# A change to a kernel

A Trainium2 kernel in raw Bass. Each change is traced through the code before it is run; then its result is given, and at the end why.

## The inputs

From the reference program:

~~~python
D_MODEL = 1024
BATCH = 1
SEQ = 256
DEPTH = 1
LRU_WIDTH = 1024
LRU_HEADS = 16
LRU_HEAD_DIM = LRU_WIDTH // LRU_HEADS
LRU_CONV = 4
LRU_C = 8.0
HYENA_WIDTH = 1024
HYENA_ORDER = 2
HYENA_CONV = 3
FILTER_EMB = 33
FILTER_BANDS = (FILTER_EMB - 1) // 2
FILTER_HIDDEN = 64
DECAY_FAST = 0.3
DECAY_SLOW = 1.5
DECAY_TARGET = 1e-2
N_BRANCHES = 2
IN_COLS = 2 * LRU_WIDTH + (HYENA_ORDER + 1) * HYENA_WIDTH + N_BRANCHES * D_MODEL
N_EXPERTS = 16
CAPACITY_FACTOR = 2
D_FF_EXPERT = 2 * D_MODEL
EPS = 1e-6
DEPTH_2 = 2
CHUNK = 64
N_MEM = 256
HEAD_DIM = 64
A_HEADS = 6
A_WIDTH = A_HEADS * HEAD_DIM
A_DECAY_LORA = 32
A_ICLR_LORA = 32
A_VRES_LORA = 32
A_GATE_LORA = 64
A_GN_EPS = 64e-5
A_PROJ = 3 * A_WIDTH + A_DECAY_LORA + A_ICLR_LORA + A_GATE_LORA
B_HEADS = 6
B_WIDTH = B_HEADS * HEAD_DIM
B_PREV_CHUNKS = 8
B_BAND = (B_PREV_CHUNKS + 1) * CHUNK
REL_MAX = 256
N_REL = CHUNK - 1 + REL_MAX + 1
C_GROUPS = 4
C_GROUP_DIM = 64
C_WIDTH = C_GROUPS * C_GROUP_DIM
X_HEADS = 4
def setup_inputs(seed=0):
    out = dict(first_inputs(seed))
    for name, value in second_inputs(seed + 1).items():
        if name != "x":
            out[name + "_2"] = value
    return out
def setup_inputs(seed=0):
    import zlib
    import numpy as np
    out = dict(_drawn_inputs(seed))
    spreads = {}
    factors = {'g_mix': 3.905,
     'lru_b_r': 8.0,
     'lru_b_i': 8.0,
     'conv_b_b': 8.0,
     'filt_b1': 5.806,
     'filt_b2': 2.816,
     'filt_freq': 8.0,
     'g_ffn': 3.399,
     'g_final': 4.459,
     'a_k_k_2': 8.0,
     'a_gn_b_2': 6.207,
     'b_q_gain_2': 5.756,
     'b_k_gain_2': 5.164,
     'norm_cross_2': 4.269,
     'norm_mem_2': 2.908,
     'x_q_gain_2': 4.378,
     'x_k_gain_2': 4.433}
    for name, (base, spread) in spreads.items():
        noise = np.random.default_rng([zlib.crc32(name.encode()), seed]).standard_normal(out[name].shape)
        drawn = base * np.exp(spread * noise) if base else spread * noise
        out[name] = __import__('jax').numpy.asarray(drawn.astype(out[name].dtype))
    for name, factor in factors.items():
        out[name] = (out[name] * factor).astype(out[name].dtype)
    return out
~~~

## The kernel

This version passes the check below. Parts that the changes do not touch are left out, as marked.

~~~python
import math
from contextlib import ExitStack
import numpy as np
import concourse.bass as bass
from concourse import mybir
F32 = mybir.dt.float32
F32R = mybir.dt.float32r
ALU = mybir.AluOpType
ACT = mybir.ActivationFunctionType
AXX = mybir.AxisListType.X
P = 128
T = 256
TT = T // P
D = 1024
KD = D // P
SLOT = 2048
RING = 4
ERING = 16
ESLOTS = 24
PAIR = 2 * ESLOTS
EXPERTS, CAP, FE = 16, 32, 2048
# ... lines 22 to 50 left out
def constant_columns():
    cols, at = {}, 0
    for n, c in (("ident", 128), ("ones", 128), ("bones", 128), ("low16", 64), ("up16", 64),
# ... lines 54 to 58 left out
def constants():
# ... lines 60 to 65 left out
    put("ident", np.eye(P))
# ... lines 67 to 105 left out
    for part, first, count in (("a_x", 0, 4), ("hy_v", 8, 4), ("hy_x1", 12, 4), ("hy_x2", 16, 4),
                               ("a_gate", 4, 4), ("gates", 20, 8)):
        plan += [(part, i, "w_in", first + i) for i in range(count)]
    for part in ("w_a_out", "w_b_out", "w_o"):
        plan += [(part, i, part, i) for i in range(4)]
    moe = len(plan)
    after = []
# ... lines 113 to 152 left out
    for part, count, reader in (("a_x", 4, "dve"), ("hy_v", 4, "dve"), ("hy_x1", 4, "dve"), ("hy_x2", 4, "dve"),
                                ("a_gate", 4, "act"), ("gates", 8, "act"),
                                ("w_a_out", 4, "dve"), ("w_b_out", 4, "dve"), ("w_o", 4, "dve")):
# ... lines 156 to 165 left out
        for part, count, reader in (("mix_in", 11, "dve"), ("state", STATES, "dve"), ("mix_rows", 4, "dve"),
                                    ("x_q", 4, "dve"), ("x_rows", 4, "dve")):
# ... lines 168 to 182 left out
def small_plan():
# ... lines 184 to 187 left out
    for part in ("v", "x1"):
# ... lines 189 to 218 left out
    for i in range(4):
        add("dve", "moe_acc", i)
    for l in range(LAYERS):
# ... lines 222 to 258 left out
        for tt in range(TT):
            for x, r in (("A", "dve"), ("AT", "dve"), ("mean", "dve"), ("P2", "act"), ("P2T", "act"), ("BT", "dve"),
# ... lines 261 to 293 left out
def program(nc, A, out):
    ctx = ExitStack()
    with ctx:
# ... lines 297 to 303 left out
        def S(name):
            if name not in sems:
                sems[name] = ctx.enter_context(nc.semaphore(name))
            return sems[name]
# ... lines 308 to 323 left out
        h_hi, h_lo = h_cut[:, 0, :, :], h_cut[:, 1, :, :]
# ... lines 325 to 328 left out
        psd = [ctx.enter_context(nc.psum_tensor(f"psd{i}", [P, 512], F32)) for i in range(4)]
# ... lines 330 to 341 left out
        ident, ones, bones = cst("ident", P), cst("ones", P), cst("bones", P)
        eps_col = con[:, CCOL["eps"]:CCOL["eps"] + 1]
        gneps_col = con[:, CCOL["gneps"]:CCOL["gneps"] + 1]
        plan, MOE, after = stream_plan()
        AFTER = MOE + EXPERTS * ESLOTS
# ... lines 347 to 355 left out
        assert len(e_ring) == ERING and PAIR % ERING == 0 and EXPERTS % 2 == 0 and MOE % RING == 0
# ... lines 357 to 409 left out
        def tri(bank, n=P):
# ... lines 411 to 414 left out
        def x_made(eng, part, l, i):
            if part in ("moe_acc", "ffn1", "ffn2"):
                XB.was_read(eng, (part, i) if part == "moe_acc" else (part, l, i))
# ... lines 418 to 437 left out
        h_tok, onehot = at(0, TT, D), at(8, TT, EXPERTS, CAP)
        weighted, PT, xs = at(12, TT, 4, CAP), at(13, T), at(14, KD, CAP)
        aff, lg, slots = at(15, TT, 16), at(15.25, TT, 16), at(15.5, TT, 16)
        sg_e, act_e, actT, ye = at(16, 512), at(18, 512), at(20, 4, P), at(22, 2, 512)
# ... lines 442 to 444 left out
        wr = v_first[:, 0, 0:KD * EXPERTS].rearrange("p (k e) -> p k e", k=KD)
# ... lines 446 to 458 left out
        MATS.update({n: [at(72 + 0.75 * (2 * i + p), HP, 64) for p in range(2)] for i, n in enumerate(
            ("A", "AT", "Aoff", "BT", "Q", "P2", "P2T", "P4", "P4T"))})
# ... lines 461 to 495 left out
            return v[:, 4 * half:4 * half + 4, tt * P:(tt + 1) * P]
        block = ctx.enter_context(nc.Block())
        @block.tensor
        def _(pe):
            def done(ins):
                ins.then_inc(x_done, 1)
            def cut(n, **kw):
                j = dense_at[n]
                pe.wait_ge(lo_cut, 2 * j + 1)
                name = list(kw)[0]
                return [w[j % 2][:, :].rearrange(f"p ({name} c) -> p {name} c", **kw) for w in (w_hi, w_lo)]
            def rest_cut(n):
                pe.wait_ge(lo_cut, 2 * dense_at[n] + 2)
            def three(o, w, a, start, stop, **kw):
                for i, (u, v) in enumerate(((0, 0), (0, 1), (1, 0))):
                    mm = pe.matmul(o, w[u], a[:, v, :], start=start and i == 0, stop=stop and i == 2, **kw)
                return mm
            def three_rows(o, a, w, start, stop):
                for i, (u, v) in enumerate(((0, 0), (1, 0), (0, 1))):
                    mm = pe.matmul(o, a[:, u, :], w[v], start=start and i == 0, stop=stop and i == 2)
                return mm
            def pair_cut(n):
                j = dense_at[n]
                pe.wait_ge(lo_cut, 2 * j + 1)
                return [w[j % 2][:, :].rearrange("p (g k c) -> p k g c", g=2, k=4) for w in (w_hi, w_lo)]
            def row_pair(key, slots, banks, a, ready=None, between=None):
                for n, (slot, kh) in enumerate(slots):
                    w = pair_cut(slot)
                    for tt in range(TT):
                        for kk in range(4):
                            k = 4 * kh + kk
                            if (tt, kk) == (0, 2):
                                rest_cut(slot)
                            if ready:
                                ready(tt, k)
                            mm = three_rows(paired(banks[tt][:, :]), a[:, :, k, tt * P:(tt + 1) * P], [v[:, kk, :, :] for v in w],
                                            (n, kk) == (0, 0), (n, kk) == (1, 3))
                        if (n, tt) == (1, 0):
                            mm.then_inc(S("first_rows"), 1)
                        elif tt:
                            mm.then_inc(slots_done, 1)
                        if between:
                            between(n, tt)
# ... lines 539 to 544 stand in the diff
            def rs_row(g):
                b = XB.claim(pe, ("rs_row", g))
                pe.wait_ge(S("rs_made"), SEAMS.index(g) + 1)
                for tt in range(TT):
                    mm = pe.transpose(b[:, tt * P:(tt + 1) * P], rs_spread[:, tt, :], ident)
                done(mm)
            def norm(g):
                b = XB.claim(pe, ("norm", g))
                for n, k in enumerate((0, 1, 4, 5)):
                    if k % 2 == 0:
                        pe.wait_ge(S("first_sums"), n // 2 + 1)
                    mm = pe.matmul(b[:, 0:T], ones, sq[:, k, :], start=(n == 0), stop=(n == 3))
                done(mm)
            def route(i):
                q = NORMS.index("g_ffn")
                s, b = (XB.bank((n,)) if i else XB.claim(pe, (n,)) for n in ("token_sq", "router"))
                pe.wait_ge(sq_ready, 4 * q + i + 1)
                for k in (2 * i, 2 * i + 1):
                    for tt in range(TT):
                        mm = pe.matmul(s[:, tt:tt + 1], router_sq[:, k, tt * P:(tt + 1) * P], ones[:, 0:1],
                                       start=(k + tt == 0), stop=(k == KD - 1), skip_group_check=True)
                if i == 3:
                    done(mm)
                pe.wait_ge(h_ready, 4 * q + i + 1)
                for k in (2 * i, 2 * i + 1):
                    for tt in range(TT):
                        mm = pe.matmul(b[:, tt * 16:tt * 16 + 16], h[:, k, tt * P:(tt + 1) * P], wr[:, k, :],
                                       start=(k + tt == 0), stop=(k == KD - 1), skip_group_check=True)
                if i == 3:
                    done(mm)
            def dense(key, rhs=h_cut, g=None, ready=None, middle=None, after_seam=None, last_turn=None):
                b = m2(DB.claim(pe, key))
                w = cut(slot_of(key), k=KD)
                by_piece = g is not None or ready is not None or after_seam is not None
                tiles = [(m, k) for k in range(KD) for m in range(2)] if by_piece else [
                    (m, k) for m in range(2) for k in range(KD)]
                for m, k in tiles:
                    if g is not None and m == 0 and k % 2 == 0:
                        pe.wait_ge(h_ready, 4 * NORMS.index(g) + k // 2 + 1)
                    if ready and m == 0 and k % 2 == 0:
                        pe.wait_ge(S(ready[0]), ready[1] + k // 2 + 1)
                    if last_turn and (m, k) == (0, 1):
# ... lines 587 to 598 left out
            def ffn(which, l, incoming, outgoing, turns, last_turns):
                g = f"norm_{which}{l}"
                def turn_fa(e):
                    b = DB.claim(pe, (which, l, "tr", e))
                    for tt in range(TT):
                        DB.was_read(pe, (which, l, "gu", e, tt))
                        for i in range(2):
                            mm = pe.transpose(m2(b)[:, i, tt * P:(tt + 1) * P], fa[:, e % 2, tt, i * P:(i + 1) * P], ident)
# ... lines 607 to 660 left out
            def conv_turn(part, i):
                DB.was_read(pe, ("hy_" + part, i))
                b = XB.claim(pe, ("hy_tr", part, i))
                for tt in range(TT):
                    for m in range(2):
                        mm = pe.transpose(b[:, (2 * tt + m) * P:(2 * tt + m + 1) * P],
                                          sq[:, 2 * (i % 2) + m, tt::TT], ident)
# ... lines 668 to 766 left out
            def token_rows(tt):
                for i in range(2):
                    b = XB.claim(pe, ("h_tok", tt, i))
                    for c in range(4):
                        mm = pe.transpose(b[:, c * P:(c + 1) * P], h[:, 4 * i + c, tt * P:(tt + 1) * P], ident)
# ... lines 772 to 776 left out
            for tt in range(TT):
                mm = pe.transpose(psd[2][0:16, tt * P:(tt + 1) * P], aff[:, tt, :], ident)
# ... lines 779 to 784 left out
            for i in range(2):
                b = XB.claim(pe, ("gain_row", i))
                for c in range(4):
                    mm = pe.transpose(b[:, c * P:(c + 1) * P], pc("g_final", 4 * i + c).broadcast_to([P, P]), ident)
                done(mm)
            acc = [XB.claim(pe, ("moe_acc", i)) for i in range(4)]
            def move_x(banks):
                for b in banks:
                    half, tt = divmod(b, 2)
                    for c in range(4):
                        mm = pe.matmul(acc[b][:, c * P:(c + 1) * P], x[:, 4 * half + c, tt * P:(tt + 1) * P], ident,
                                       start=(c == 0), stop=False, skip_group_check=True)
                return mm
            move_x(range(2))
            pe.wait_ge(S("slotT"), 1)
            for tt in range(TT):
                mm = pe.transpose(psd[3][:, tt * 16:tt * 16 + 16], slotT[:, tt * P:(tt + 1) * P], ident[0:16, 0:16])
            mm.then_inc(S("slots_turned"), 1)
            move_x(range(2, 4)).then_inc(S("x_moved"), 1)
            pe.wait_ge(S("mem_rooted"), 1)
            XB.was_read(pe, ("h_tok", 1, 1))
            turn = psd[0][:, :].rearrange("p (b n) -> p b n", b=4)
            def landed(pair, s):
                pe.wait_ge(e_land[s % ERING], pair * (16 * PAIR // ERING) + 16 * (s // ERING + 1))
            def down_rows(s):
                return e_ring[s % ERING].rearrange("p (i c) -> p i c", i=2)
            def expert(pair, e, keys):
                first = e * ESLOTS
                pe.wait_ge(S("onehot"), 1 if e == 0 else 2)
                def gather(ks):
                    for k in ks:
                        for tt in range(TT):
                            mm = pe.matmul(psd[1][:, k * CAP:(k + 1) * CAP], h_tok[:, tt, k * P:(k + 1) * P],
                                           onehot[:, tt, bass.ds(2 * pair + e, 1), :].rearrange("p a c -> p (a c)"),
                                           start=(tt == 0), stop=(tt == 1))
                    mm.then_inc(S("xs_made"), 1)
                def wide(t):
                    s = first + t
                    landed(pair, s)
                    for j in range(4):
                        mm = pe.matmul(psd[t // 8][32 * j:32 * j + 32, :], xs[:, t % 8, :],
                                       e_ring[s % ERING][:, j * 512:(j + 1) * 512], start=(t % 8 == 0), stop=(t % 8 == 7),
                                       skip_group_check=True)
                    mm.then_inc(slots_done, 1)
                gather(range(4))
                pe.wait_ge(S("xs_ready"), 4 * pair + 2 * e + 1)
                for t in range(4):
                    wide(t)
                gather(range(4, KD))
                pe.wait_ge(S("xs_ready"), 4 * pair + 2 * e + 2)
                for t in range(4, 16):
# ... lines 836 to 842 stand in the diff
                                      weighted[:, tt, :, :].rearrange("p j c -> p (j c)"), ident)
                mm.then_inc(S("PT_made"), 1)
                pe.wait_ge(S("actT"), 2 * pair + e + 1)
                pe.wait_ge(S("mem_normed"), 1)
                pe.wait_ge(S("kv_w_landed"), 32 * pair + 16 * e + 16)
                w = kv_w.rearrange("p (k c) -> p k c", k=KD)
                for m in range(2):
                    tile = slice(m * P, (m + 1) * P)
                    for k in range(KD):
                        a, b = (w[:, k, tile], mem_n[e][:, k, :]) if keys else (mem_n[e][:, k, tile], w[:, k, :])
                        mm = pe.matmul(m2(psd[0])[:, m, :], a, b, start=(k == 0), stop=(k == KD - 1))
                mm.then_inc(S("kv_made"), 1)
                for t in range(0, 8, 2):
                    for q in (t, t + 1):
                        landed(pair, first + 16 + q)
                    for half in range(2):
                        for j in range(4):
                            n, kt_ = first + 16 + t + j // 2, 2 * t + j
                            mm = pe.matmul(psd[2 + half][32 * j:32 * j + 32, :],
                                           actT[:, kt_ % 4, 32 * (kt_ // 4):32 * (kt_ // 4) + 32],
                                           down_rows(n)[:, j % 2, half * 512:(half + 1) * 512], start=(t == 0), stop=(t == 6),
                                           skip_group_check=True)
                            if half == 1 and j >= 2:
                                mm.then_inc(slots_done, 1)
                pe.wait_ge(S("PT_ready"), 2 * pair + e + 1)
                if keys:
                    pe.wait_ge(S("k_squared"), 2 * pair + e + 1)
                    for m in range(2):
                        mm = pe.matmul(psd[1][:, 0:T], ones, k_sq[:, m, :], start=(m == 0), stop=(m == 1))
                    mm.then_inc(S("k_summed"), 1)
                pe.wait_ge(S("ye_ready"), 4 * pair + 2 * e + 2)
                for b in range(4):
                    half, tt = divmod(b, 2)
                    pe.matmul(acc[b][:, :], PT[:, tt * P:(tt + 1) * P], ye[:, half, :], start=False, stop=False,
                              skip_group_check=True).then_inc(S("moe_sum"), 1)
                pe.wait_ge(S("kv_read"), 2 * pair + e + 1)
                if keys:
                    pe.wait_ge(S("k_root"), 2 * pair + e + 1)
            for keys in (True, False):
                with pe.Fori(0 if keys else 4, 4 if keys else 8) as pair:
                    for e in range(2):
                        expert(pair, e, keys)
            pe.drain().then_inc(x_done, 4)
            for i in range(3):
                turn_piece("norm_ffn10", "moe_acc", 0, i)
            for l in range(LAYERS):
                ffn("ffn1", l, ("ffn2", l - 1) if l else ("moe_acc", 0), f"norm_mix{l}", (2, 3) if l else (3,), (2,))
# ... lines 890 to 896 left out
                def roots_back(name, spread_):
                    for tt in range(TT):
                        b = tri(XB.claim(pe, (name, l, tt)))
                        for q in range(HP):
                            mm = pe.transpose(b[:, q, :],
                                              spread_[:, tt, 2 * q:2 * q + 2, :].rearrange("p h n -> p (h n)"), ident)
# ... lines 903 to 963 left out
                for tt in range(TT):
                    b = XB.claim(pe, ("av_tr", l, tt))
                    for q in range(HP):
                        mm = pe.transpose(tri(b)[:, q, :], pb[:, 16 + q, tt * P:(tt + 1) * P], ident)
# ... lines 968 to 976 left out
                def prob_back(hd):
                    pe.wait_ge(S("score_exp"), 6 * l + hd + 1)
                    b = XB.claim(pe, ("prob_tr", l, hd))
                    for j in range(3):
                        mm = pe.transpose(tri(b)[:, j, :], prob[:, hd, j * P:(j + 1) * P], ident)
# ... lines 982 to 1004 left out
                for tt in range(TT):
                    b = tri(XB.claim(pe, ("att_share", l, tt)))
                    for q in range(HP):
                        mm = pe.transpose(b[:, q, :], share[:, tt, 2 * q:2 * q + 2, :].rearrange("p h n -> p (h n)"),
                                          ident)
                    done(mm)
                rows = [slice(64 * p, 64 * p + 64) for p in range(2)]
                def turned(tt, names):
                    for x_ in names:
                        src = {"a": al, "b": be, "k": kt, "v": ts[:, 6:9, :]}[x_]
# ... lines 1015 to 1019 left out
                        for q in range(HP):
                            mm = pe.transpose(tri(b)[:, q, :], src[:, q, tt * P:(tt + 1) * P], ident)
# ... lines 1022 to 1052 left out
                def gn_scale(tt):
                    pe.wait_ge(S("gn_spread"), 2 * l + tt + 1)
                    b = tri(XB.claim(pe, ("rs", l, tt)))
                    for q in range(HP):
                        mm = pe.transpose(b[:, q, :], spread[:, 2 * q:2 * q + 2, :].rearrange("p h n -> p (h n)"), ident)
# ... lines 1058 to 1071 left out
                for tt in range(TT):
# ... lines 1073 to 1096 left out
                    pair("A", al, be)
# ... lines 1098 to 1100 left out
                    mats("P2", "AT", mat("A"), wait=after("A", "AT"))
                    mats("P2T", "A", mat("AT"))
# ... lines 1103 to 1256 left out
                for hd in range(4):
                    pe.wait_ge(S("xprob"), 4 * l + hd + 1)
                    b = XB.claim(pe, ("xprob_tr", l, hd))
                    for mt in range(2):
                        for it in range(TT):
                            mm = pe.transpose(m2(b)[:, mt, it * P:(it + 1) * P],
                                              xprob[:, 2 * hd + it, mt * P:(mt + 1) * P], ident)
# ... lines 1264 to 1286 left out
        def _(act):
# ... lines 1288 to 1291 left out
            def cut_weights(j, n, half):
# ... lines 1293 to 1296 left out
                src, hi = ring[n % RING][:, c], w_hi[j % 2][:, c]
                if n in paired_slots:
                    c = slice(half * 512, (half + 1) * 512)
                    src, hi = paired(ring[n % RING][:, :])[:, :, c], paired(w_hi[j % 2][:, :])[:, :, c]
                act.activation(hi, src, ACT.Copy).then_inc(hi_cut, 1)
            cutter = Cutter(act, cut_weights)
            pieces = [0]
            def cut_act(src, hi, ready=None):
# ... lines 1305 to 1309 left out
                copy(hi, src).then_inc(S("act_hi_cut"), 1)
            ffn_pieces = [0]
            def cut_acts(src, hi, pieces_=range(4), mid=None):
                for i in pieces_:
                    two = slice(2 * i, 2 * i + 2)
                    cut_act(src[:, two, :], hi[:, two, :])
                if mid:
                    mid()
            def norm(g, part=None, l=None, src=None, hi=h_hi, each=None, between=None, before_cut=None, mid=None):
                q = NORMS.index(g)
                src = x if src is None else src
                if q:
                    act.wait_ge(h_ready, 4 * q)
                for i in range(4):
# ... lines 1324 to 1327 left out
                    act.activation(sq[:, 2 * i:2 * i + 2, :], src[:, 2 * i:2 * i + 2, :],
# ... lines 1329 to 1359 left out
            def ffn_to_ffn(g, part, l):
                key = after_seam[g][0]
                cutter.upto(SN[key, 0])
                for i in range(2):
                    seam_square(part, l, i)
                    seam_hi(g, i, h_hi)
                cutter.upto(SN[key, 1])
                seam_square(part, l, 2)
                for i in (2, 3):
                    seam_hi(g, i, h_hi)
# ... lines 1370 to 1372 left out
            def ffn_to_mix(g, part, l):
                key = ("mix_in", l)
                cutter.upto(SN[key, 0])
                for i in range(2):
                    seam_square(part, l, i)
                    seam_hi(g, i, h_hi)
                for i in (2, 3):
                    seam_hi(g, i, h_hi)
# ... lines 1381 to 1405 left out
            def cross_to_ffn(g, l):
                key = after_seam[g][0]
                rows_out(g, "x_o", "x_rows", l, SN[key, 0], h_hi)
                for i in (2, 3):
                    cutter.upto(SN[key, 1], i - 2)
                    seam_hi(g, i, h_hi)
# ... lines 1412 to 1446 left out
            for part, dst in (("v", v_tok), ("x1", x1_tok)):
                for i in range(4):
                    cut_ahead(cutter, ("hy_" + part, i))
                    b = x_ready(act, "hy_tr", part, i)
                    read(copy(dst[:, :, i * 256:(i + 1) * 256], b[:, :].rearrange("p (t c) -> p t c", t=TT)))
# ... lines 1452 to 1454 left out
            def lru(d, first, *second):
                if d:
                    act.wait_ge(S("lru_scan"), 1)
                for kind, (dst, bias) in enumerate(((lr, "lru_b_r"), (li, "lru_b_i"))):
                    for i in range(4):
                        b = m2(x_ready(act, "lru", d, kind, i))
                        for m in range(2):
                            c = 2 * i + m
                            ins = act.activation(dst[:, c, :], b[:, m, :], ACT.Sigmoid, bias=pc(bias, 8 * d + c))
# ... lines 1464 to 1491 left out
            cut_acts(le, h_hi)
# ... lines 1493 to 1512 left out
            cut_acts(x2, h_hi)
# ... lines 1514 to 1542 left out
            def expert(pair, e, keys):
# ... lines 1544 to 1562 left out
                    act.dma_start(kv[e, bass.ds(pair, 1), :, :].rearrange("a p c -> (a p) c"),
# ... lines 1564 to 1569 left out
            def from_moe():
                g, key = "norm_ffn10", dense0[0]
                def moe_square(i):
                    act.wait_ge(S("moe_sum"), 4 * (EXPERTS - 1) + i + 1)
                    act.activation(moe_squares[:, i, :], XB.bank(("moe_acc", i))[:, :], ACT.Square,
                                   accum_out=moe_sums[:, i:i + 1]).then_inc(S("moe_squared"), 1)
# ... lines 1576 to 1579 left out
                seam_hi(g, 0, h_hi)
                moe_square(2)
                cutter.upto(SN[key, 1], 0)
                seam_hi(g, 1, h_hi)
                moe_square(3)
                cutter.upto(SN[key, 1])
                for i in (2, 3):
                    seam_hi(g, i, h_hi)
                for i in range(4):
                    seam_square("moe_acc", 0, i)
# ... lines 1590 to 1593 left out
            for l in range(LAYERS):
                if l == 0:
                    from_moe()
                    act.wait_ge(S("kv_stage_free"), 16 + 16 * EXPERTS)
# ... lines 1598 to 1601 left out
                def lora(kind, dst, bias):
                    for i in range(2):
                        b = m2(x_ready(act, "lora", l, kind, i))
                        for m in range(2 if i == 0 else 1):
                            j = 2 * i + m
                            ins = copy(dst[:, j, :], b[:, m, :]) if bias is None else act.activation(
                                dst[:, j, :], b[:, m, :], ACT.Sigmoid, bias=pc(f"{bias}{l}", j))
# ... lines 1609 to 1694 left out
                for tt in range(TT):
                    for name, dst in (("P2", "P2"), ("P2T", "P2T"), ("P4", "P4"), ("P4T", "P4T"), ("P8", "P2"),
# ... lines 1697 to 1701 left out
                        for p in range(2):
# ... lines 1703 to 1706 left out
                            else:
                                read(copy(MATS[dst][p][:, :, :], tri(b, P if name == "WU" else 64)))
                        if tt == 0 and name == "P4T":
                            copy(h_hi[:, 3:8, :], ycat[:, 3:8, :]).then_inc(S("mix_rest_hi"), 1)
# ... lines 1711 to 1718 left out
                def mix_hi(tt):
                    tok = slice(tt * P, (tt + 1) * P)
                    act.wait_ge(S("mix_made"), 2 * l + tt + 1)
                    copy(h_hi[:, 0:3, tok], ycat[:, 0:3, tok]).then_inc(S("mix_hi"), 1)
# ... lines 1723 to 1756 left out
        def _(dve):
# ... lines 1758 to 1763 left out
            def cut_weights(j, n, half):
# ... lines 1765 to 1767 left out
                src, hi, lo = (v[:, c] for v in (ring[n % RING], w_hi[j % 2], w_lo[j % 2]))
                if n in paired_slots:
                    c = slice(half * 512, (half + 1) * 512)
                    src, hi, lo = (paired(v[:, :])[:, :, c] for v in (ring[n % RING], w_hi[j % 2], w_lo[j % 2]))
                tt_(lo, src, hi.bitcast(F32), ALU.subtract).then_inc(lo_cut, 1)
            cutter = Cutter(dve, cut_weights)
            pieces = [0]
            def cut_act(src, hi, lo):
                pieces[0] += 1
                dve.wait_ge(S("act_hi_cut"), pieces[0])
                return tt_(lo, src, hi.bitcast(F32), ALU.subtract)
            def low(src, hi, lo, i, flag):
                two = slice(2 * i, 2 * i + 2)
                cut_act(src[:, two, :], hi[:, two, :], lo[:, two, :]).then_inc(S(flag), 1)
            def cut_acts(src, flag=None, pieces_=range(4)):
                dve.drain().then_inc(S("act_made"), len(pieces_))
                for i in pieces_:
                    two = slice(2 * i, 2 * i + 2)
                    cut_act(src[:, two, :], h_hi[:, two, :], h_lo[:, two, :])
                if flag:
                    dve.drain().then_inc(S(flag), 1)
            def norm(g, dst=None, src=None, halves_=(h_hi, h_lo), within=None, mid=None):
                src = x if src is None else src
# ... lines 1791 to 1793 left out
                dst = h if dst is None else dst
                for i in range(5):
                    if i < 4:
                        for k in (2 * i, 2 * i + 1):
                            ins = dve.scalar_tensor_tensor(out=dst[:, k, :], in0=src[:, k, :], scalar=pc(g, k),
                                                           in1=rstd[:, :], op0=ALU.mult, op1=ALU.mult)
                        ins.then_inc(S("act_made") if halves_ else h_ready, 1)
                    if i and halves_:
                        two = slice(2 * i - 2, 2 * i)
                        cut_act(dst[:, two, :], *(v[:, two, :] for v in halves_)).then_inc(h_ready, 1)
# ... lines 1804 to 1807 left out
            def seam_lo(g, i, hi, lo):
                pieces[0] += 1
                dve.wait_ge(S("act_hi_cut"), pieces[0])
                b, hi, lo = XB.bank(("seam", g, i)), turned_to(hi, i), turned_to(lo, i)
                for c in range(4):
                    ins = dve.scalar_tensor_tensor(out=lo[:, c, :], in0=b[:, c * P:(c + 1) * P], scalar=pc(g, 4 * (i // 2) + c),
                                                   in1=hi[:, c, :].bitcast(F32), op0=ALU.mult, op1=ALU.subtract)
                ins.then_inc(x_read["seam"], 1)
# ... lines 1816 to 1837 left out
            def ffn_to_ffn(g, evict):
# ... lines 1839 to 1843 left out
                seam_lo(g, 0, h_hi, h_lo)
                cutter.upto(a)
                seam_lo(g, 1, h_hi, h_lo)
# ... lines 1847 to 1849 left out
                seam_lo(g, 2, h_hi, h_lo)
                cutter.upto(b)
                seam_lo(g, 3, h_hi, h_lo)
                row_sums_made(g)
                row_scales(g)
            def ffn_to_mix(g, evict, l):
# ... lines 1856 to 1859 left out
                seam_lo(g, 0, h_hi, h_lo)
                evict(2)
                seam_lo(g, 1, h_hi, h_lo)
                evict(3)
                cutter.upto(SN[key, 0])
                seam_lo(g, 2, h_hi, h_lo)
                seam_lo(g, 3, h_hi, h_lo)
# ... lines 1867 to 1869 left out
            def rows_out(g, slots, l, following, evict, hi, lo):
# ... lines 1871 to 1878 left out
                seam_lo(g, 0, hi, lo)
                cutter.upto(following, 0)
                seam_lo(g, 1, hi, lo)
# ... lines 1882 to 1884 left out
            def mix_to_cross(g, evict, l):
                key = ("x_q", l)
                rows_out(g, "mix_out", l, SN[key, 0], evict, mn_hi, mn_lo)
                for i in (2, 3):
                    seam_lo(g, i, mn_hi, mn_lo)
# ... lines 1890 to 1892 left out
            def cross_to_ffn(g, evict, l):
                key = after_seam[g][0]
                rows_out(g, "x_o", l, SN[key, 0], evict, h_hi, h_lo)
                for i in (2, 3):
                    cutter.upto(SN[key, 1], i - 2)
                    seam_lo(g, i, h_hi, h_lo)
# ... lines 1899 to 1976 left out
            def conv(b, dst, taps, centre, w, bias):
                b = m2(b)
                order = [centre] + [j for j in range(taps) if j != centre]
                for j in order:
                    o = j - centre
                    for m in range(2):
                        if o == 0:
                            ins = dve.tensor_scalar(dst[m], b[:, m, :], w(j, m), bias(m), ALU.mult, ALU.add)
                        else:
                            a0, a1 = max(0, -o), T - max(0, o)
                            ins = dve.scalar_tensor_tensor(out=dst[m][:, a0:a1], in0=b[:, m, a0 + o:a1 + o],
                                                           scalar=w(j, m), in1=dst[m][:, a0:a1],
# ... lines 1989 to 1997 left out
            for part, base in (("v", 0), ("x1", 8), ("x2", 16)):
                for i in range(4):
                    b = d_ready(dve, ("hy_" + part, i))
                    if part == "x2":
                        dst = [x2[:, 2 * i + m, :] for m in range(2)]
                    else:
                        dst = [sq[:, 2 * (i % 2) + m, :] for m in range(2)]
# ... lines 2005 to 2007 left out
                    conv(b, dst, 3, 1, lambda j, m: pc("conv_b_w", 24 * j + base + 2 * i + m),
# ... lines 2009 to 2048 left out
            for i in range(4):
                low(le, h_hi, h_lo, i, "lru_out")
# ... lines 2051 to 2093 left out
            for n in range(2):
# ... lines 2095 to 2113 left out
                for i in range(4):
# ... lines 2115 to 2120 left out
                    else:
# ... lines 2122 to 2124 left out
                        if i:
                            low(x2, h_hi, h_lo, i - 1, "z_cut")
            low(x2, h_hi, h_lo, 3, "z_cut")
# ... lines 2128 to 2174 left out
            dve.drain()
            for some in (slice(0, 2), slice(2, EXPERTS)):
                n = some.stop - some.start
                for tt in range(TT):
                    tt_(onehot[:, tt, some, :], cst("iota", CAP).unsqueeze(1).broadcast_to([P, n, CAP]),
                        slots[:, tt, some].unsqueeze(2).broadcast_to([P, n, CAP]), ALU.is_equal)
                dve.drain().then_inc(S("onehot"), 1)
            dve.wait_ge(S("mem_rooted"), 1)
            dve.reciprocal(rmem, rmem).then_inc(S("mem_root"), 1)
            for l in range(LAYERS):
                tt_(k_gain[:, l, :], *(par[:, PCOL[f"x_{n}_gain{l}"]:PCOL[f"x_{n}_gain{l}"] + 2] for n in "qk"),
                    ALU.mult)
            def expert(pair, e, keys):
                first = MOE + e * ESLOTS
                for n, ks in enumerate((slice(0, 4), slice(4, KD))):
                    dve.wait_ge(S("xs_made"), 4 * pair + 2 * e + n + 1)
                    dve.tensor_copy(xs[:, ks, :].rearrange("p k c -> p (k c)"),
                                    psd[1][:, ks.start * CAP:ks.stop * CAP]).then_inc(S("xs_ready"), 1)
                for tt in range(TT):
                    tt_(weighted[:, tt, :, :],
                        onehot[:, tt, bass.ds(2 * pair + e, 1), :].broadcast_to([P, 4, CAP]),
                        aff[:, tt, bass.ds(2 * pair + e, 1)].unsqueeze(2).broadcast_to([P, 4, CAP]), ALU.mult)
                dve.drain()
                dve.wait_ge(slots_done, PAIR * pair + first + 16)
                dve.wait_ge(S("sg_e"), 2 * pair + e + 1)
                tt_(act_e, psd[1][:, :], sg_e, ALU.mult).then_inc(S("act_e"), 1)
                dve.wait_ge(S("PT_made"), 2 * pair + e + 1)
                dve.tensor_copy(PT, psd[1][:, 0:T]).then_inc(S("PT_ready"), 1)
                dve.wait_ge(slots_done, PAIR * pair + first + ESLOTS)
                dve.tensor_copy(ye[:, 1, :], psd[3][:, :]).then_inc(S("ye_ready"), 1)
                if keys:
                    dve.wait_ge(S("k_root"), 2 * pair + e + 1)
                    dve.reciprocal(k_rs, k_rs)
                    dve.drain()
                    dve.wait_ge(S("kv_read"), 2 * pair + e + 1)
                    for m in range(2):
                        c = slice(m * T, (m + 1) * T)
                        dve.scalar_tensor_tensor(out=kv_st[:, c], in0=kv_st[:, c], scalar=k_gain[:, e, m:m + 1],
                                                 in1=k_rs, op0=ALU.mult, op1=ALU.mult)
                    dve.drain().then_inc(S("k_scaled"), 1)
            for keys in (True, False):
                with dve.Fori(0 if keys else 4, 4 if keys else 8) as pair:
# ... lines 2217 to 2234 stand in the diff
                seam_lo(g, 2, h_hi, h_lo)
                cutter.upto(b)
                seam_lo(g, 3, h_hi, h_lo)
                row_sums_made(g)
                row_scales(g)
            from_moe("norm_ffn10")
            for l in range(LAYERS):
                ffn("ffn1", l, f"norm_mix{l}")
                def project(i):
                    b, m = m2(d_ready(dve, (("mix_in", l), i))), 2 if i < 10 else 1
                    dread(tt_(pb[:, 2 * i:2 * i + m, :], b[:, 0:m, :], by_token[:, 0:m, :], ALU.mult))
                    cut_ahead(cutter, (("mix_in", l), i))
                mu, gain = par[:, PCOL[f"a_mu{l}"]:PCOL[f"a_mu{l}"] + 10], tiny[:, 36:37]
                r_, k_, v_ = ts[:, 0:3, :], ts[:, 3:6, :], ts[:, 6:9, :]
                dve.tensor_scalar(tiny[:, 0:10], mu, -1.0, 1.0, ALU.mult, ALU.add)
                tt_(gain, pc(f"b_q_gain{l}"), pc(f"b_k_gain{l}"), ALU.mult)
                def shift(rows_):
                    dve.drain()
                    for j in rows_:
                        dve.tensor_scalar(ts[:, j, :], pb[:, j, :], tiny[:, j:j + 1], None, ALU.mult)
                    dve.drain()
                    for j in rows_:
                        dve.scalar_tensor_tensor(out=ts[:, j, 1:T], in0=pb[:, j, 0:T - 1], scalar=mu[:, j:j + 1],
                                                 in1=ts[:, j, 1:T], op0=ALU.mult, op1=ALU.add)
                    dve.drain()
                def head_roots(roots, spread_, flag):
                    for tt in range(TT):
                        ins = dve.tensor_copy(spread_[:, tt, :, :],
                                              roots[:, tt::2].unsqueeze(2).broadcast_to([P, 6, 64]))
                    ins.then_inc(S(flag), 1)
                for i in range(10):
                    project(i)
                    if i < 5:
                        shift((2 * i, 2 * i + 1))
                    if i == 2:
                        for j in range(HP):
                            ins = dve.tensor_scalar(kk[:, j, :], k_[:, j, :], pc(f"a_k_k{l}", j), None, ALU.mult)
                        ins.then_inc(S("kk_raw"), 1)
                    if i == 4:
                        dve.drain().then_inc(S("ts_made"), 1)
                    if i == 5:
                        XB.was_read(dve, ("kk_norm", l))
# ... lines 2277 to 2347 left out
                def masked(tt, name, n=64):
                    for p in range(2):
                        b = tri(x_ready(dve, name, l, tt, p), n)
                        for dst, mk in {"A": (("Aoff", "off32"), ("A", "low16")), "AT": (("AT", "up16"),),
                                        "BT": (("BT", "up32"),), "CT": (("CT", "upi32"),),
                                        "DT": (("DT", "upi32"),)}[name]:
                            ins = tt_(MATS[dst][p], b, mask(mk, n), ALU.mult)
# ... lines 2355 to 2384 left out
                def mix_lo(tt):
                    tok = slice(tt * P, (tt + 1) * P)
                    dve.wait_ge(S("mix_hi"), 2 * l + tt + 1)
                    return tt_(h_lo[:, 0:3, tok], ycat[:, 0:3, tok], h_hi[:, 0:3, tok].bitcast(F32), ALU.subtract)
# ... lines 2389 to 2403 left out
                for tt in range(TT):
# ... lines 2405 to 2407 left out
                    masked(tt, "A")
# ... lines 2409 to 2434 left out
                    else:
                        dve.wait_ge(S("mix_rest_hi"), l + 1)
                        tt_(h_lo[:, 3:8, :], ycat[:, 3:8, :], h_hi[:, 3:8, :].bitcast(F32),
# ... lines 2438 to 2502 left out
        def _(pool):
            def load(dst, src, flag):
                pool.dma_start(dst, src).then_inc(S(flag), 16)
            d_ready(pool, ("a_x", 0))
            load(bd[:, :, :, :], A["lru_bd"].rearrange("p (s c n) -> p s c n", s=4, c=KD), "bd_in")
            pool.wait_ge(S("lru_scan"), 2)
            load(zT, A["zT"], "filt_in")
            load(filt_w[0:33, 0:64], A["filt_w1"], "filt_in")
            for c in (64, 128):
                load(filt_w[0:64, c:c + 64], A["filt_w2"], "filt_in")
            load(decay[:, 1, :], A["deltas"].broadcast_to([P, D]), "filt_in")
            load(at(0, 6 * T), A["dft"], "dft_in")
            pool.wait_ge(S("lru_out"), 4)
            w3 = A["filt_w3"].rearrange("i (n d h c) -> n d i h c", n=2, d=2, h=2)
            for n in range(2):
                for d in range(2):
                    load(w3h[n][64 * d:64 * d + 64, :, :], w3[n, d], f"w3_in{n}")
                load(bias_row[n], A["filt_bias"][:, n * D:(n + 1) * D], f"bias_in{n}")
            pool.wait_ge(S("z_tok"), 4)
            load(wr, A["w_router"].rearrange("(k p) e -> p k e", p=P), "wr_in")
            pool.wait_ge(S("z_cut"), 4)
            load(mem[:, :, :], A["memT"].rearrange("(k p) t -> p k t", p=P), "mem_in")
# ... lines 2525 to 2542 left out
            for l in range(LAYERS):
                DB.was_read(pool, ("ffn1", l, "gu", 0, 0))
                load(rbias[:, :, :], A["rel_bias"][l].rearrange("p (h n) -> p h n", h=6), f"att_in{l}")
                load(poolw[:, :, :], A["pool_w"][l].rearrange("p (m n) -> p m n", m=2), f"att_in{l}")
                load(lora_up, A["lora_up"][l], f"lora_in{l}")
                if l:
                    load(vdn[:, :, :], A["a_v_down"].rearrange("(q p) n -> p q n", p=P), f"lora_in{l}")
                    load(vup, A["a_v_up"], f"lora_in{l}")
# ... lines 2551 to 2560 left out
                    pool.tensor_copy(vf, v_)
                pool.drain().then_inc(S("v_made"), 1)
                DB.was_read(pool, (("mix_in", l), 10))
                pool.memset(up[:, :, 0:16], 0.0)
                pool.tensor_copy(up[:, :, 16:16 + T], pb[:, 19:21, :])
                pool.drain()
                src, start = up, 0
                for step, dst in ((1, wa), (2, wb), (4, wa), (8, wb)):
                    start += step
                    pool.tensor_tensor(dst[:, :, start:], src[:, :, start:], src[:, :, start - step:16 + T - step], ALU.add)
                    pool.drain()
                    tile, half = ((0, 0), (0, 1), (1, 0), (1, 1))[int(math.log2(step))]
                    r = slice(64 * half, 64 * half + 64)
                    inv_n = con[r, CCOL["invcnt"] + tile * T:CCOL["invcnt"] + (tile + 1) * T]
                    pool.tensor_tensor(sq[r, 6 + tile, :], dst[r, tile, 16:16 + T], inv_n, ALU.mult)
                    pool.drain()
                    src = dst
                pool.drain()
                pool.tensor_tensor(up[:, :, 16:16 + T], sq[:, 6:8, :], up[:, :, 16:16 + T], ALU.subtract)
                pool.drain().then_inc(S("pooled"), 1)
                pool.wait_ge(S("state_sum"), STATES * (l + 1))
                pool.wait_ge(S("kv_stage_free"), 16 + 16 * EXPERTS)
                load(xk[:, :, :].rearrange("p (i m) t -> p i (m t)", m=2), kv[l, 0:4].rearrange("i p c -> p i c"),
                     f"kv_in{l}")
                for i in range(4):
                    load(xv[:, :, i * 256:(i + 1) * 256], kv[l, 4 + i].rearrange("p (t c) -> p t c", t=TT),
                         f"kv_in{l}")
        @block.sync
        def _(sp):
            def slot(n, src, words=SLOT):
                if n >= RING:
                    sp.wait_ge(lo_cut, 2 * (n - RING + 1))
                sp.dma_start(ring[n % RING][:, 0:words], src).then_inc(land[n % RING], 16)
            sp.dma_start(x[:, :, :], A["xT"].rearrange("(k p) t -> p k t", p=P)).then_inc(S("x_in"), 16)
            sp.dma_start(con[:, :], A["consts"]).then_inc(S("con_in"), 16)
            sp.dma_start(par[:, :], A["params"]).then_inc(S("par_in"), 16)
            for n, (_, _, name, i) in enumerate(plan):
                slot(n, A[name][i])
            def expert_slot(s, pair):
                e8, t = 16 * pair + 8 * (s // ESLOTS), s % ESLOTS
                dst = e_ring[s % ERING]
                if t < 16:
# ... lines 2603 to 2610 stand in the diff
                    sp.wait_ge(S("z_cut"), 4)
                elif s == ERING_SCR + 5:
                    sp.wait_ge(S("merged"), 4)
                elif ERING_RING <= s < ERING_RING + RING:
                    sp.wait_ge(lo_cut, 2 * (MOE - RING + s - ERING_RING + 1))
                elif s == ERING_CUT:
                    sp.wait_ge(slots_done, MOE - 1)
                elif s == ERING_CUT + 2:
                    sp.wait_ge(slots_done, MOE)
                expert_slot(s, 0)
            def kv_slot(l, j):
                sp.dma_start(kv_w, A["x_wkv"][l, bass.ds(j, 1), :, :].rearrange("a p c -> (a p) c")).then_inc(
                    S("kv_w_landed"), 16)
            XB.was_read(sp, ("token_sq",))
            kv_slot(0, 0)
            with sp.Fori(0, EXPERTS // 2 - 1) as pair:
                for s in range(ERING, PAIR + ERING):
                    sp.wait_ge(slots_done, PAIR * pair + (MOE + s - ERING + 1))
                    expert_slot(s, pair)
                    if s == 16 + ERING - 1:
                        sp.wait_ge(S("kv_made"), 2 * pair + 1)
                        kv_slot(1, pair)
                    if s == ESLOTS + 16 + ERING - 1:
                        sp.wait_ge(S("kv_made"), 2 * pair + 2)
                        kv_slot(0, pair + 1)
            for s in range(ERING, PAIR):
                sp.wait_ge(slots_done, PAIR * (EXPERTS // 2 - 1) + MOE + s - ERING + 1)
                expert_slot(s, EXPERTS // 2 - 1)
                if s == 16 + ERING - 1:
                    sp.wait_ge(S("kv_made"), EXPERTS - 1)
                    kv_slot(1, EXPERTS // 2 - 1)
            for m, (_, _, name, (l, i, *kh)) in enumerate(after):
                n = AFTER + m
                if m < RING:
                    sp.wait_ge(slots_done, FREE + ERING_RING + m + 1)
                else:
                    sp.wait_ge(lo_cut, 2 * (dense_at[n - RING] + 1))
                src, dst = A[name][l, i], ring[n % RING][:, :]
                if n in paired_slots:
                    tiles = (i, i + FSTEPS + 1, FSTEPS) if kh else (2 * (i // 2), 2 * (i // 2) + 2, 1)
                    part = kh[0] if kh else 1 - i % 2 if name == "mix_out" else i % 2
                    src = A[name][l, tiles[0]:tiles[1]:tiles[2], :, part * 1024:(part + 1) * 1024].rearrange("g p c -> p g c")
                    dst = paired(dst)
                elif name.endswith("_wo") and name.startswith("ffn"):
                    src = src.rearrange("i p c -> p i c")
                    dst = dst.rearrange("p (i c) -> p i c", i=2)
                elif name == "mix_in" and i == 10:
                    src, dst = src[:, 0:KD * P], dst[:, 0:KD * P]
                sp.dma_start(dst, src).then_inc(land[n % RING], 16)
# ... lines 2660 to 2663 left out
def kernel(**inputs):
# ... lines 2665 to 2699 left out
    feed = {
# ... lines 2701 to 2706 left out
        "w_gate": a["w_gate"].reshape(EXPERTS * KD, P, FE), "w_up": a["w_up"].reshape(EXPERTS * KD, P, FE),
        "w_down": a["w_down"].reshape(EXPERTS * 8, 2, P, D),
# ... lines 2709 to 2724 left out
    A, arrays = {}, {}
    for name, v in feed.items():
        arrays[f"in_{name}"] = np.ascontiguousarray(v)
        A[name] = nc.dram_tensor(f"in_{name}", v.shape, F32, kind="ExternalInput").ap()
    out = nc.dram_tensor("out_x", (D, T), F32, kind="ExternalOutput").ap()
    program(nc, A, out)
    r = run_bass_kernel_spmd(nc, [arrays], core_ids=[0])
    return np.ascontiguousarray(r.results[0]["out_x"].T)[None]
~~~

## The check

Each version is built for the chip and then run in the instruction-level simulator with its race detector on. The run must end, and the outputs must be finite and agree with the reference within bounds. A version can fail by a data race, a semaphore race, a deadlock, NaN or inf, wrong values, a read of memory that it has not written, or a refusal by the build. The simulator fills memory that was never written with NaN and refuses most reads of bytes that still belong to an earlier tile.

## Change 1, to the kernel above

~~~diff
--- before.py
+++ after.py
@@ -539,6 +539,8 @@
             def turn_piece(g, part, l, i):
                 b = XB.claim(pe, ("seam", g, i))
                 x_made(pe, part, l, i)
+                if part == "moe_acc":
+                    pe.wait_ge(S("moe_squared"), i + 1)
                 for c in range(4):
                     mm = pe.transpose(b[:, c * P:(c + 1) * P], piece(i)[:, c * P:(c + 1) * P], ident)
                 mm.then_inc(S("seam_turned"), 1)
@@ -836,7 +838,8 @@
                     wide(t)
                 pe.wait_ge(S("act_e"), 2 * pair + e + 1)
                 for b4 in range(4):
-                    mm = pe.transpose(turn[:, b4, :], act_e[:, b4 * P:(b4 + 1) * P], ident)
+                    odd = 256 * (b4 // 2) + b4 % 2
+                    mm = pe.transpose(turn[:, b4, :], act_e[:, odd:odd + 255:2], ident)
                 mm.then_inc(S("turned"), 1)
                 for tt in range(TT):
                     mm = pe.transpose(psd[1][:, tt * P:(tt + 1) * P],
@@ -2217,18 +2220,18 @@
                     for e in range(2):
                         expert(pair, e, keys)
             def scale_moe(i):
-                dve.wait_ge(S("moe_squared"), i + 1)
+                dve.wait_ge(S("moe_sum"), 4 * (EXPERTS - 1) + i + 1)
                 half = i // 2
                 read(tt_(piece(i), XB.bank(("moe_acc", i))[:, :], gain_row[:, half * 512:(half + 1) * 512], ALU.mult))
             def from_moe(g):
                 key = after_seam[g][0]
                 a, b = SN[key, 0], SN[key, 1]
+                scale_moe(0)
                 cutter.upto(a, 0)
-                scale_moe(0)
+                scale_moe(1)
+                scale_moe(2)
+                seam_lo(g, 0, h_hi, h_lo)
                 cutter.upto(a)
-                scale_moe(1)
-                seam_lo(g, 0, h_hi, h_lo)
-                scale_moe(2)
                 seam_lo(g, 1, h_hi, h_lo)
                 scale_moe(3)
                 cutter.upto(b, 0)
@@ -2603,8 +2606,7 @@
                     src = A["w_gate" if t < 8 else "w_up"][bass.ds(e8 + t % 8, 1), :, :]
                     src = src.rearrange("a p c -> (a p) c")
                 else:
-                    src = A["w_down"][bass.ds(e8 + t - 16, 1), :, :, :].rearrange("a i p c -> p (a i) c")
-                    dst = dst.rearrange("p (i c) -> p i c", i=2)
+                    src = A["w_down"][bass.ds(e8 + t - 16, 1), :, :, :].rearrange("a i (p j) c -> (a i p) (j c)", j=2)
                 sp.dma_start(dst, src).then_inc(e_land[s % ERING], 16)
             for s in range(ERING):
                 if s == ERING_SCR:
~~~

### Trace

1. Hunks in order.
   - `turn_piece` on PE: for `moe_acc` it gains a wait on `moe_squared` >= i+1 before writing the `seam` bank.
   - The expert transposes: `turn` (`psd[0]`) takes columns `odd:odd+255:2` of `act_e`.
   - `scale_moe` on DVE: its wait moves from `moe_squared` to `moe_sum`.
   - DVE `from_moe`: `scale_moe` 0, 1 and 2 now precede `seam_lo` 0, and `cutter.upto(a)` follows it.
   - `expert_slot` on SP: `w_down` rows reach `e_ring` in a new order, without the `dst` rearrange.

2. Column slices. `b4`=0 gives 0..254, `b4`=1 gives 1..255, `b4`=2 gives 256..510 and `b4`=3 gives 257..511. Each has 128 elements and stays inside 512. Transposes of stride-2 fp32 already occur as `sq[:, ..., tt::TT]`, and the output `turn[:, b4, :]` stays contiguous.

3. Do activations and weights still pair? `wide` puts feature 512j+n in `act_e[32j+c, n]`. After the transpose, partition q of `actT` block b4, group j, holds feature 512j + 256(b4//2) + 2q + b4%2. The consumer uses `kt_ % 4` and `kt_ // 4`, so the feature is 256(kt//2) + 2q + kt%2. The new DMA view has i=2, p=64, j=2, so partition q=64i+p receives rows 128i+2p+j = 2q+j. `down_rows(n)[:, j % 2, ...]` reads block j%2 of slot t + j//2, and `kt_`=2t+j. For t=0, j=3, both sides are 256+2q+1. For t=6, j=3, kt=15 gives 1792+2q+1 on both sides. Every product has the same row.

4. Is the DMA view legal? `A["w_down"]` is [128, 2, 128, 1024]. The i stride is 131072 and p has 64 steps of 2048, so i and p merge; j and c merge into 2048 contiguous words. `a` has size 1, as in the gate load. The source is [128, 2048], matching the ring slot. `e_land` still gains 16 per load, so `landed` keeps its counts.

5. Does the DVE reorder deadlock? PE turn 0 needs `scale_moe(0)` and square 0. ACT prints `seam_hi(g, 0, h_hi)` before `moe_square(2)`; turn 2 therefore waits for ACT to pass seam 0, which needs turn 0 only. DVE performs scales 0, 1 and 2 without needing a turn, then `seam_lo(0)` needs `seam_hi(0)`. Moving `cutter.upto(a)` behind `seam_lo(0)` is the order of `ffn_to_ffn`, whose ACT side also cuts before its first seam. Lines 1576 to 1579 and the body of `Cutter` are left out; no printed wait closes a cycle.

6. Can PE overwrite a bank that ACT still reads? `add("dve", "moe_acc", i)` records only the DVE reader. Formerly its wait on `moe_squared` covered ACT as well. The added PE wait now covers ACT for the bank released by piece i, if `seam` i follows `moe_acc` i in the rotation; the plan lines that settle the mapping are left out. The `moe_squared` values 1 to 4 come from ACT alone, in order, so the wait has a single meaning.

7. What orders ACT and DVE on the accumulator bank itself? ACT runs `act.wait_ge(S("moe_sum"), 4 * (EXPERTS - 1) + i + 1)` and then Square over the whole `XB.bank(("moe_acc", i))`. DVE now waits on exactly the same value, 61 for i=0, and multiplies from all 512 columns of that bank. PE releases both together. The removed `moe_squared` wait was the only edge from the ACT read to the DVE read, and the new PE wait comes after both. For i=0, nothing printed orders DVE before ACT either. Neither read changes the data, so no value is overwritten.

8. Does read against read count? The Trainium skill's PSUM page states that ScalarE and VectorE touching one bank and quadrant at once collide, reads against reads included, and that colliding readers mostly get wrong data. Both accesses span all 128 partitions, hence all four quadrants. The banks of pieces 1, 2 and 3 lose the same edge.

9. The `piece(i)` write: PE's `move_x` reads of `x` precede the final `moe_sum` on the in-order matmul stream, so the earlier write meets no reader of the old contents.

10. The weight permutation is consistent and no cycle appears. The outstanding fault is the unordered ACT and DVE access to each `moe_acc` bank, begun by one shared semaphore value. The forecast is a PSUM bank conflict reported as a race; the doubt is whether the detector counts two reads.

Verdict before the run: it fails with a data race (chance of passing: 45 in 100).

### Result

The version failed with a data race.

~~~text
PsumBankConflict: PSUM bank conflict (core 0): Activation READ(psx3) and the earlier DVE READ(psx3) both use PSUM bank 7, partitions 0-31, and nothing orders them: the earlier instruction is DVE instruction #575 and engine Activation is only synchronized with DVE instructions through #574.
Prior Instruction I-15159 : DVE TensorTensor wait:S[moe_sum]>=61 out=[dt.float32@x_set:[[2048, 128], [1, 512]]] in=[dt.float32@psx3_set:[[512, 128], [1, 512]], dt.float32@v_first_set:[[1024, 128], [1, 512]]] op=AluOpType.mult  update:S[small_read_dve]++1
Current Instruction I-12341 : ACT Activation wait:S[moe_sum]>=61 out=[dt.float32@scr_set+10240:[[24576, 128], [1, 512]], dt.float32@seam_set+12:[[64, 128], [1, 1]]] in=[dt.float32@psx3_set:[[512, 128], [1, 512]], 0, 1, 0] func=ActivationFunctionType.Square  update:S[moe_squared]++1
~~~

## Trying a fix

Steps 7 and 8 found it: DVE #575 is `scale_moe(0)`, the Activation Square is `moe_square(0)`, both wait `moe_sum` >= 61 and read `psx3`, bank 7. DVE must again wait on `moe_squared`; reversing the order would rest on ACT's left-out cutter calls. The shared helper covers all four banks.

~~~diff
--- before.py
+++ after.py
@@ -2221,5 +2221,5 @@
                         expert(pair, e, keys)
             def scale_moe(i):
-                dve.wait_ge(S("moe_sum"), 4 * (EXPERTS - 1) + i + 1)
+                dve.wait_ge(S("moe_squared"), i + 1)
                 half = i // 2
                 read(tt_(piece(i), XB.bank(("moe_acc", i))[:, :], gain_row[:, half * 512:(half + 1) * 512], ALU.mult))
~~~

Each DVE read of a `moe_acc` bank now follows ACT's completed Square. The new order stays: `scale_moe(2)` before `seam_lo(g, 0, h_hi, h_lo)` needs `moe_square(2)`, which directly follows ACT's `seam_hi(g, 0, h_hi)` and hence only needs turn 0. The PE wait becomes redundant but harmless. The remaining risk is a deadlock through left-out cutter waits, now that `cutter.upto(a)` is later, or a hidden fault behind the first; both look small. Chance of passing: 88 in 100.

The patched version passed the check.

The run confirms that restoring the DVE wait cures the conflict, and that the later `cutter.upto(a)` does not deadlock in the simulator; the patched version was not run on a chip. It gives up the change's direct start of `scale_moe` on `moe_sum`. The permutation and reorder stay, though no run tested either alone. The PE wait on `moe_squared` is now redundant and could go. The remark on reversing the order rested on left-out lines.

## Why change 1 failed

The deciding rule, from the PSUM page of the Trainium skill, is that two engines must not use one bank and quadrant at once, two reads included. Before the change, DVE's wait on `moe_squared` protected these reads, because that semaphore rises when the Square completes. The page measured ScalarE and VectorE reads colliding on trn2, with the error raised and mostly wrong data. An overlap on a chip would therefore do harm; whether these two reads overlap there is not run.

The trace in hindsight. The forecast of a PSUM bank conflict was right. Step 7 decided it by finding the same value in both waits, and step 8 supplied the rule for reads. The result settles step 10's doubt, "whether the detector counts two reads": it does. Steps 5 and 6 rested partly on left-out lines, the body of `Cutter` and the bank plan, and said so. The patched version keeps the column and `w_down` permutation and the DVE reorder, which supports steps 2 to 5 in the simulator. It leaves step 6 untested, since DVE again waits for ACT before PE follows it.

To carry over. When a wait on one reader's completion is replaced by a wait on the common producer, check whether both readers are different engines on one PSUM bank and quadrant; two reads there still need an order, and a wait added on a third engine downstream does not give it.
